# A change to a kernel

A Trainium2 kernel in Tile. Each change is traced through the code before it is run; then its result is given, and at the end why.

## The inputs

From the reference program:

~~~python
D_MODEL = 1024
BATCH = 1
SEQ = 1024
DEPTH = 2
PLE_DIM = 256
EPS = 1e-6
MLA_HEADS = 4
MLA_Q_RANK = 384
MLA_KV_RANK = 256
MLA_NOPE = 128
MLA_ROPE = 64
MLA_V = 128
MLA_WIDTH = MLA_HEADS * MLA_V
ROPE_THETA = 10000.0
Q_BLOCK = 128
GLA_HEADS = 4
GLA_DK = 64
GLA_DV = 128
GLA_WIDTH = GLA_HEADS * GLA_DV
GLA_GATE_RANK = 16
GLA_TAU = 16.0
GLA_CHUNK = 64
D_MIX = MLA_WIDTH + GLA_WIDTH
IN_SPLITS = (
    MLA_Q_RANK,
    MLA_KV_RANK,
    MLA_ROPE,
    MLA_WIDTH,
    GLA_HEADS * GLA_DK,
    GLA_HEADS * GLA_DK,
    GLA_WIDTH,
    GLA_GATE_RANK,
    GLA_GATE_RANK,
    GLA_WIDTH,
)
D_IN = sum(IN_SPLITS)
kernel_name = "hymba_mla_gla_bidir_encoder"
_drawn_inputs = setup_inputs
def setup_inputs(seed: int = 0) -> dict:
    key = jax.random.key(seed)
    ks = jax.random.split(key, 24)
    nrm = lambda k, shape, fan_in: jax.random.normal(k, shape, jnp.float32) * fan_in ** -0.5
    gain = lambda k, shape: 1.0 + 0.02 * jax.random.normal(k, shape, jnp.float32)
    L = DEPTH
    x = jax.random.normal(ks[0], (BATCH, SEQ, D_MODEL), jnp.float32)
    p = jax.random.normal(ks[1], (DEPTH, BATCH, SEQ, PLE_DIM), jnp.float32)
    offs = jax.random.randint(ks[2], (BATCH, 1), 0, 1024, dtype=jnp.int32)
    positions = offs + jnp.arange(SEQ, dtype=jnp.int32)[None, :]
    return {
        "x": x,
        "p": p,
        "positions": positions,
        "ln_mix": gain(ks[3], (L, D_MODEL)),
        "w_in": nrm(ks[4], (L, D_MODEL, D_IN), D_MODEL),
        "mla_q_norm": gain(ks[5], (L, MLA_Q_RANK)),
        "w_uq": nrm(ks[6], (L, MLA_Q_RANK, MLA_HEADS * (MLA_NOPE + MLA_ROPE)), MLA_Q_RANK),
        "mla_kv_norm": gain(ks[7], (L, MLA_KV_RANK)),
        "w_ukv": nrm(ks[8], (L, MLA_KV_RANK, MLA_HEADS * (MLA_NOPE + MLA_V)), MLA_KV_RANK),
        "gla_w_gate_fwd": nrm(ks[9], (L, GLA_GATE_RANK, GLA_HEADS * GLA_DK), GLA_GATE_RANK),
        "gla_b_gate_fwd": 0.1 * jax.random.normal(ks[10], (L, GLA_HEADS * GLA_DK), jnp.float32),
        "gla_w_gate_bwd": nrm(ks[11], (L, GLA_GATE_RANK, GLA_HEADS * GLA_DK), GLA_GATE_RANK),
        "gla_b_gate_bwd": 0.1 * jax.random.normal(ks[12], (L, GLA_HEADS * GLA_DK), jnp.float32),
        "gla_out_norm": gain(ks[13], (L, GLA_DV)),
        "w_out": nrm(ks[14], (L, D_MIX, D_MODEL), D_MIX),
        "ple_norm": gain(ks[15], (L, D_MODEL)),
        "w_ple_gate": nrm(ks[16], (L, D_MODEL, D_MODEL), D_MODEL),
        "w_ple_proj": nrm(ks[17], (L, PLE_DIM, D_MODEL), PLE_DIM),
        "final_norm": gain(ks[18], (D_MODEL,)),
    }
def setup_inputs(seed=0):
    import zlib
    import numpy as np
    out = dict(_drawn_inputs(seed))
    spreads = {}
    factors = {'ln_mix': 2.869,
     'mla_q_norm': 8.0,
     'mla_kv_norm': 8.0,
     'gla_b_gate_fwd': 3.733,
     'gla_b_gate_bwd': 3.884,
     'gla_out_norm': 5.47,
     'ple_norm': 195.749,
     'final_norm': 24.372}
    for name, (base, spread) in spreads.items():
        noise = np.random.default_rng([zlib.crc32(name.encode()), seed]).standard_normal(out[name].shape)
        drawn = base * np.exp(spread * noise) if base else spread * noise
        out[name] = __import__('jax').numpy.asarray(drawn.astype(out[name].dtype))
    for name, factor in factors.items():
        out[name] = (out[name] * factor).astype(out[name].dtype)
    return out
~~~

## The kernel

This version passes the check below.

~~~python
from contextlib import ExitStack
import numpy as np
import concourse.bass as bass
import concourse.tile as tile
from concourse import mybir
from concourse._compat import with_exitstack
from concourse.masks import make_identity
F32 = mybir.dt.float32
F32R = mybir.dt.float32r
I32 = mybir.dt.int32
U32 = mybir.dt.uint32
AF = mybir.ActivationFunctionType
ALU = mybir.AluOpType
AX = mybir.AxisListType
PSUM = bass.MemoryType.PSUM
P = 128
S = 1024
D = 1024
DEPTH = 2
HC = 512
EPS = 1e-6
NH = 4
CH = 64
NCH = S // CH
TAU = 16.0
SCALE = 192.0 ** -0.5
T_SMALL, T_GQ, T_GK, T_GV, T_CKV, T_CQ, T_GG, T_GA = 0, 1, 3, 5, 9, 11, 14, 18
N_IN = 22
TAIL = (slice(0, 736), slice(736, 1024))
KEEP = (4, 5, 6, 7)
V_LN, V_QN, V_KVN, V_ON, V_PN, V_BG, V_LAYER = 0, 8, 11, 13, 14, 22, 26
V_FIN = DEPTH * V_LAYER
V_INV = V_FIN + 8
NV = V_INV + 1
BUFS = (41, 3, 2, 5)
WTAG = "aux"
ORDER = ("K0 R0 Q0 G0+ Z0 V0 K1 S0 Z1 V1 O0 S1 Q1 D0 Z2 G1 G2 P0 O1 S2 C0 Z3 D1 C1 N0 D2 O2 S3 G3 M0 A0 O3 X0 A1 E0 A2 A3+ H0 k0 T0 s0 v0 H2 k1+ s1 k2 b0 H1 k3 s2 y1 b1 H3+ s3 b2 v1 s4 y0 y3 b3 y2 s5 b4 w0 w1+ s6 w2 b5 w3+ s7 w4 b6 w5+ s8 w6 w7 b7",
         "Q0 K0 Z0 V0 S0 Z1 V1 S1 Q1 K1 Z2 G0 O0 S2 G1 Z3 G2+ C0 O1 D0 O2 S3 G3 C1 N0 D1 D2+ O3 M0 X0 A0 A1 E0 A2 k0 y2 H0 A3 T0 s0 v0 H3 k1+ s1 H1 b0 H2 s2 k2 b1 s3 y0 k3+ b2 v1 s4 y3 y1 b3 s5 b4 w0 w1+ s6 w2+ b5 w3 s7 w4 b6 w5+ s8 w6+ w7 b7")
ENG = dict(at="V", qi="V", qb="P", og="P", gate="P", sq="V", kT="A", put="A", o="A", ple="A", hadd="V")
TCKW = {"schedule_with_timeline_sim": True}
@with_exitstack
def hybrid_encoder(ctx: ExitStack, tc: tile.TileContext, xT, pT, pos, vecs, w_in, wq, wk, wv,
                   wz, w_out, w_gate, w_proj, outT, dbg=None):
    nc = tc.nc
    dbg = dbg or {}
    cp = ctx.enter_context(tc.tile_pool(name="const", bufs=1))
    wp = ctx.enter_context(tc.tile_pool(name="wp", bufs=2))
    rp = ctx.enter_context(tc.tile_pool(name="rp", bufs=BUFS[0]))
    sp = ctx.enter_context(tc.tile_pool(name="sp", bufs=BUFS[1]))
    pp = ctx.enter_context(tc.tile_pool(name="pp", bufs=2, space=PSUM))
    def dram(shape, name):
        return tc.dram_tile(shape, F32, name=name)
    ident = cp.tile([P, P], F32, name="ident")
    make_identity(nc, ident)
    ones = cp.tile([P, 1], F32, name="ones")
    nc.vector.memset(ones, 1.0)
    ones_r = cp.tile([P, P], F32R, name="ones_r")
    nc.vector.memset(ones_r.bitcast(F32), 1.0)
    mask = cp.tile([P, 2, CH], F32, name="mask")
    wide = cp.tile([P, P], F32, name="wide")
    for d, sgn in ((0, 1), (1, -1)):
        nc.vector.memset(wide, 1.0)
        nc.gpsimd.affine_select(out=wide, in_=wide, pattern=[[sgn, P]], compare_op=ALU.is_ge,
                                fill=0.0, base=0, channel_multiplier=-sgn)
        for half in (slice(0, CH), slice(CH, P)):
            nc.vector.tensor_copy(mask[half, d], wide[half, half])
    rmask = cp.tile([P, S], mybir.dt.bfloat16, name="rmask")
    nc.gpsimd.memset(rmask, 1.0)
    nc.gpsimd.memset(rmask.rearrange("p (n c) -> p n c", c=CH)[:, :, 0:1], 0.0)
    vec = cp.tile([P, NV], F32, name="vec")
    def bank2(tag="mm"):
        return pp.tile([P, 2, HC], F32, tag=tag, name="ps")
    def on(site):
        return {"P": nc.gpsimd, "V": nc.vector}[ENG[site]]
    def copy(site, dst, src):
        if ENG[site] == "A":
            nc.scalar.activation(dst, src, AF.Copy)
        else:
            nc.vector.tensor_copy(dst, src)
    other = [False]
    first = [True]
    def pick(tag):
        return {"mm": "aux", "aux": "mm"}[tag] if other[0] else tag
    def flat(t):
        return t.rearrange("p a b -> p (a b)")
    def st(shape=(P, S), dt=F32, name="st"):
        return sp.tile(list(shape), dt, tag="st", name=name)
    def mt(dt=F32, name="mt"):
        return rp.tile([P, S], dt, tag="r", name=name)
    def dump(name, ap):
        if name in dbg:
            nc.sync.dma_start(dbg[name], ap)
    def split(hi, lo, src, scale=None):
        if scale is not None:
            nc.scalar.activation(hi, src, AF.Copy, scale=scale)
            nc.vector.scalar_tensor_tensor(lo, src, scale, hi.bitcast(F32), op0=ALU.mult, op1=ALU.subtract)
            return
        nc.scalar.activation(hi, src, AF.Copy)
        nc.vector.tensor_tensor(lo, src, hi.bitcast(F32), op=ALU.subtract)
    def split_gain(hi, lo, src, g):
        nc.scalar.activation(hi, src, AF.Copy, scale=g)
        nc.vector.scalar_tensor_tensor(lo, src, g, hi.bitcast(F32), op0=ALU.mult, op1=ALU.subtract)
    def load_split(src, n, dst=None):
        raw = wp.tile([P, HC], F32, tag="wr", name="wr", bufs=BUFS[2])
        hi, lo = dst or (wp.tile([P, HC], F32R, tag=t, name=t, bufs=BUFS[3]) for t in ("wh", "wl"))
        with tc.high_priority():
            nc.sync.dma_start(raw[:, :n], src)
        nc.scalar.activation(hi[:, :n], raw[:, :n], AF.Copy)
        if first[0]:
            nc.gpsimd.tensor_tensor(lo[:, :n], raw[:, :n], hi[:, :n].bitcast(F32), op=ALU.subtract)
        else:
            nc.scalar.activation(lo[:, :n], raw[:, :n], AF.Copy, scale=-1.0)
            nc.gpsimd.dma_start(lo[:, :n], src, accum_op=ALU.add)
        return hi, lo
    def load_w8(src, keep=False):
        ops = []
        if keep:
            whole = mt(F32R, "kwh"), mt(F32R, "kwl")
        for half in range(2):
            c = slice(half * HC, (half + 1) * HC)
            hi, lo = load_split(src[:, c], HC, [t[:, c] for t in whole] if keep else None)
            ops += [(hi[:, k * P:(k + 1) * P], lo[:, k * P:(k + 1) * P]) for k in range(4)]
        return ops
    def mm3(ps, ws, xs):
        n = len(ws)
        for i, ((wh, wl), (xh, xl)) in enumerate(zip(ws, xs)):
            for j, (a, b) in enumerate(((wh, xh), (wl, xh), (wh, xl))):
                for c in range(2):
                    nc.tensor.matmul(ps[:, c, :], lhsT=a, rhs=b[:, c * HC:(c + 1) * HC],
                                     start=(i == 0 and j == 0), stop=(i == n - 1 and j == 2))
    def rstd(acc, width, n=S, tmp=st, res=mt, col=None):
        if isinstance(acc, tuple):
            mat, parts = ones_r.bitcast(F32), acc
        else:
            mat, parts = ones_r, (tmp(dt=F32R, name="sqh"), tmp(dt=F32R, name="sql"))
            split(parts[0][:, :n], parts[1][:, :n], acc)
        ps = flat(bank2("aux"))
        for c in range(0, n, HC):
            w = slice(c, min(c + HC, n))
            for i, part in enumerate(parts):
                nc.tensor.matmul(ps[:, w], lhsT=mat, rhs=part[:, w], start=(i == 0), stop=(i == len(parts) - 1))
        r = res(name="rstd")
        nb = n // 32
        nc.vector.transpose(r[:, :n], ps[:, :n])
        a = cp.tile([P, 32], F32, tag="nwa", name="nwa", bufs=2)[:, :nb]
        y = cp.tile([P, 32], F32, tag="nwy", name="nwy", bufs=2)[:, :nb]
        t = cp.tile([P, 32], F32, tag="nwt", name="nwt", bufs=2)[:, :nb]
        nc.vector.tensor_scalar(a, r[:, :n].rearrange("p (b i) -> p b i", i=32)[:, :, 0], 0.5 / width, 0.5 * EPS,
                                op0=ALU.mult, op1=ALU.add)
        nc.vector.tensor_scalar(y.bitcast(I32), a.bitcast(I32), 1, None, op0=ALU.arith_shift_right)
        nc.vector.tensor_scalar(y.bitcast(I32), y.bitcast(I32), -1.0, float(0x5F3759DF - 2 ** 22 - 2 ** 31),
                                op0=ALU.mult, op1=ALU.add)
        for _ in range(3):
            nc.vector.tensor_tensor(t, y, y, op=ALU.mult)
            nc.vector.tensor_tensor(t, t, a, op=ALU.mult)
            nc.vector.scalar_tensor_tensor(y, t, -1.5, y, op0=ALU.add, op1=ALU.mult)
        if col is not None:
            for g in range(4):
                nc.vector.tensor_copy(col[g * 32:(g + 1) * 32], y.rearrange("p (b g) -> p g b", g=4)[g * 32:(g + 1) * 32, g])
        nc.vector.transpose(r[:, :n], y.unsqueeze(2).to_broadcast((P, nb, 32)))
        return r
    class SquareSum:
        def __init__(self):
            self.acc = None
        def add(self, t, eng=None):
            if self.acc is None:
                self.acc = mt(name="acc")
                nc.scalar.activation(self.acc, t, AF.Square)
            else:
                q = st(name="sq")
                nc.scalar.activation(q, t, AF.Square)
                (eng or on("sq")).tensor_tensor(self.acc, self.acc, q, op=ALU.add)
    projd = [dram([8, P, S], f"projd{i}") for i in range(DEPTH)]
    h1d = dram([8, P, S], "h1d")
    cosd = dram([32, S], "cosd")
    sind = dram([32, S], "sind")
    def ple_projection(i):
        ops = []
        for k in range(2):
            raw = st(name="praw")
            hi, lo = mt(F32R, name="ph"), mt(F32R, name="pl")
            n = HC if (i, k) == (0, 0) else S
            for c in range(0, S, n):
                with ExitStack() as first:
                    if n == HC:
                        first.enter_context(tc.high_priority())
                    nc.sync.dma_start(raw[:, c:c + n], pT[i, k][:, c:c + n])
                split(hi[:, c:c + n], lo[:, c:c + n], raw[:, c:c + n])
            ops.append((hi, lo))
        for g in range(4):
            hi, lo = load_split(w_proj[i, g], HC)
            for c in range(2):
                ps = bank2()
                mm3(ps, [(hi[:, (k * 2 + c) * P:(k * 2 + c + 1) * P],
                          lo[:, (k * 2 + c) * P:(k * 2 + c + 1) * P]) for k in range(2)], ops)
                o = st(name="po")
                copy("ple", o, flat(ps))
                nc.sync.dma_start(projd[i][g * 2 + c], o)
    def rotary_tables():
        n = S // 4
        work = mt(name="rot")
        kk, ang, *rs = (work[:, i * n:(i + 1) * n] for i in range(4))
        posi = kk.bitcast(I32)
        for b in range(4):
            nc.sync.dma_start(posi[b * 32:(b + 1) * 32], pos[:, b * n:(b + 1) * n].to_broadcast((32, n)))
        nc.vector.tensor_copy(ang, posi)
        nc.vector.tensor_scalar(ang, ang, vec[:, V_INV:V_INV + 1], None, op0=ALU.mult)
        MAGIC = 12582912.0
        TWO_PI = 2.0 * np.pi
        C1 = 6.28125
        C2 = float(np.float32(np.round((TWO_PI - C1) * 2 ** 20) / 2 ** 20))
        C3 = float(np.float32(TWO_PI - C1 - C2))
        for r, dst, quarter in zip(rs, (sind, cosd), (0.0, 0.25)):
            nc.vector.tensor_scalar(kk, ang, 1.0 / TWO_PI, quarter, op0=ALU.mult, op1=ALU.add)
            nc.vector.tensor_scalar(kk, kk, MAGIC, None, op0=ALU.add)
            nc.vector.tensor_scalar(kk, kk, -MAGIC, None, op0=ALU.add)
            nc.vector.scalar_tensor_tensor(r, kk, -C1, ang, op0=ALU.mult, op1=ALU.add)
            nc.vector.scalar_tensor_tensor(r, kk, -C2, r, op0=ALU.mult, op1=ALU.add)
            nc.vector.scalar_tensor_tensor(r, kk, -C3, r, op0=ALU.mult, op1=ALU.add)
            if quarter:
                nc.vector.tensor_scalar(r, r, float(np.pi / 2), None, op0=ALU.add)
            nc.vector.tensor_scalar(r, r, 3.1415925, -3.1415925, op0=ALU.min, op1=ALU.max)
            nc.scalar.activation(r, r, AF.Sin)
            for b in range(4):
                nc.sync.dma_start(dst[:, b * n:(b + 1) * n], r[b * 32:(b + 1) * 32])
    ple_projection(0)
    nc.sync.dma_start(vec, vecs)
    xs = []
    sq = SquareSum()
    for k in range(8):
        raw = mt(name="xraw")
        nc.sync.dma_start(raw, xT[k])
        hi, lo = mt(F32R, "x0h"), mt(F32R, "x0l")
        split_gain(hi, lo, raw, vec[:, V_LN + k:V_LN + k + 1])
        sq.add(raw, nc.gpsimd if k % 2 else nc.vector)
        xs.append((hi, lo))
    for L in range(DEPTH):
        vb = L * V_LAYER
        def gv(off, j):
            return vec[:, vb + off + j:vb + off + j + 1]
        gad = dram([4, P, S], f"gad{L}")
        ygd = dram([4, P, S], f"ygd{L}")
        rc = cp.tile([P, 8], F32, tag="rc", name="rc", bufs=2)
        r_x = rstd(sq.acc, D, col=rc)
        afb = mt(name="afb").rearrange("p (d t c) -> p d t c", d=2, c=CH)
        nc.gpsimd.memset(afb, 0.0)
        wzr = st(name="wzr")[0:32, 0:HC]
        wzt = mt(F32R, name="wzt")[:, 0:HC]
        nc.sync.dma_start(wzr, wz[L])
        nc.scalar.activation(wzt[0:32], wzr, AF.Copy)
        nc.scalar.activation(wzt[32:64], wzr, AF.Copy)
        nc.vector.tensor_tensor(wzt[64:96], wzr, wzt[0:32].bitcast(F32), op=ALU.subtract)
        def in_tile(t, tag="mm"):
            ps = bank2(pick(tag))
            mm3(ps, load_w8(w_in[L, t]), xs)
            return ps
        def in_small():
            ps = in_tile(T_SMALL)
            o = mt(name="small")
            nc.vector.tensor_tensor(o[0:32], flat(ps)[0:32], r_x[0:32], op=ALU.mult)
            lr = mt(F32R, name="lr")
            nc.scalar.activation(lr[0:32], o[0:32], AF.Copy)
            nc.vector.tensor_tensor(lr[32:64], o[0:32], lr[0:32].bitcast(F32), op=ALU.subtract)
            nc.scalar.activation(lr[64:96], o[0:32], AF.Copy)
            nc.vector.tensor_tensor(o[64:128], flat(ps)[64:128], r_x[64:128], op=ALU.mult)
            return o, lr
        def in_qk(t, j, scale, tag="mm"):
            ps = flat(in_tile(t + j, tag))
            pair = (mt(name="gqk0"), mt(name="gqk1"))
            for o, own, other in ((pair[0], slice(0, CH), slice(CH, P)), (pair[1], slice(CH, P), slice(0, CH))):
                nc.vector.scalar_tensor_tensor(o[own], ps[own], scale, r_x[own], op0=ALU.mult, op1=ALU.mult)
                nc.sync.dma_start(o[other], o[own])
            return pair
        def in_v(pair):
            ps = [flat(bank2(tag)).rearrange("p (t c) -> p t c", c=2 * P) for tag in ("mm", "aux")]
            for b in range(4):
                src = w_in[L, T_GV + 2 * pair + b // 2]
                hi, lo = load_split(src[:, (b % 2) * HC:(b % 2 + 1) * HC], HC)
                for k in (2 * b, 2 * b + 1):
                    c = slice((k % 2) * 2 * P, (k % 2 + 1) * 2 * P)
                    for t in range(8):
                        tok = slice(t * P, (t + 1) * P)
                        for n, (x_, w_) in enumerate(((xs[k][0], hi), (xs[k][0], lo), (xs[k][1], hi))):
                            nc.tensor.matmul(ps[t // 4][:, t % 4, :], lhsT=x_[:, tok], rhs=w_[:, c],
                                             start=(k == 0 and n == 0 and t % 2 == 0),
                                             stop=(k == 7 and n == 2 and t % 2 == 1))
            res = []
            for half in range(2):
                v = mt(name="gv").rearrange("p (t c) -> p t c", c=2 * P)
                nc.vector.tensor_tensor(v, ps[half], rc[:, half * 4:half * 4 + 4].unsqueeze(2).to_broadcast((P, 4, 2 * P)),
                                        op=ALU.mult)
                res.append(v)
            return [[res[t // 4][:, t % 4, h * P:(h + 1) * P] for t in range(8)] for h in range(2)]
        def in_gate(t, j, tile=st):
            ps = in_tile(t + j)
            o = tile(name="gate")
            nc.vector.tensor_tensor(o, flat(ps), r_x, op=ALU.mult)
            nc.scalar.activation(o, o, AF.Silu)
            return o
        def in_ga(j):
            nc.sync.dma_start(gad[j], in_gate(T_GA, j))
        def gla_decay(h, q2, k2):
            ps = bank2("aux")
            for c in range(2):
                nc.tensor.matmul(ps[:, c, :], lhsT=wzt[0:96, h * P:(h + 1) * P], rhs=lr[0:96, c * HC:(c + 1) * HC],
                                 start=True, stop=True)
            z, a = mt(name="z"), mt(name="a")
            bg = gv(V_BG, h)
            nc.scalar.activation(z, flat(ps), AF.Identity, bias=bg)
            nc.scalar.activation(a, flat(ps), AF.Abs, bias=bg)
            nc.scalar.activation(a, a, AF.Exp, scale=-1.0)
            nc.scalar.activation(a, a, AF.Ln, bias=1.0)
            nc.vector.scalar_tensor_tensor(z, z, 0.0, a, op0=ALU.min, op1=ALU.subtract)
            b = mt(name="b")
            nc.vector.tensor_tensor_scan(b[0:CH], rmask[0:CH], z[0:CH], 0.0, op0=ALU.mult, op1=ALU.add)
            nc.vector.tensor_tensor_scan(b[CH:P, ::-1], rmask[CH:P], z[CH:P, ::-1], 0.0, op0=ALU.mult, op1=ALU.add)
            b3 = b.rearrange("p (n c) -> p n c", c=CH)
            ref = cp.tile([P, NCH], F32, tag="ref", name="ref", bufs=2)
            last = cp.tile([P, NCH], F32, tag="last", name="last", bufs=2)
            for rows, ri, li in ((slice(0, CH), CH // 2 - 1, CH - 1), (slice(CH, P), CH // 2, 0)):
                nc.vector.tensor_copy(ref[rows], b3[rows, :, ri])
                nc.vector.tensor_copy(last[rows], b3[rows, :, li])
            d = mt(name="d")
            nc.vector.tensor_tensor(d.rearrange("p (n c) -> p n c", c=CH), b3,
                                    ref.unsqueeze(2).to_broadcast((P, NCH, CH)), op=ALU.subtract)
            nc.vector.tensor_tensor(ref, last, ref, op=ALU.subtract)
            nc.scalar.activation(ref, ref, AF.Exp, scale=1.0 / TAU)
            nc.scalar.activation(last, last, AF.Exp, scale=1.0 / TAU)
            beta, alpha = ref, last
            qi = mt(name="qi")
            nc.scalar.activation(qi, d, AF.Exp, scale=1.0 / TAU)
            nc.scalar.activation(d, d, AF.Exp, scale=-1.0 / TAU)
            nc.scalar.activation(b, b, AF.Exp, scale=1.0 / TAU)
            nc.vector.tensor_tensor(d, d, k2, op=ALU.mult)
            nc.vector.tensor_tensor(k2.rearrange("p (n c) -> p n c", c=CH), d.rearrange("p (n c) -> p n c", c=CH),
                                    beta.unsqueeze(2).to_broadcast((P, NCH, CH)), op=ALU.mult)
            on("qi").tensor_tensor(qi, qi, q2, op=ALU.mult)
            on("qb").tensor_tensor(b, b, q2, op=ALU.mult)
            return qi, d, b, k2, alpha
        def gla_state(h, v, dec):
            qi, ki, qb, ks_, alpha = dec
            fp = flat(bank2("aux"))
            for t in range(8):
                nc.tensor.transpose(out=fp[:, t * P:(t + 1) * P], in_=ks_[:, t * P:(t + 1) * P], identity=ident)
            kT = mt(name="kT")
            copy("kT", kT, fp)
            kT = kT.rearrange("p (a b) -> p a b", b=P)
            s0, s1 = (mt(name=n).rearrange("p (n c) -> p n c", c=P) for n in ("s0", "s1"))
            nc.gpsimd.memset(s0[0:CH, 0, :], 0.0)
            nc.gpsimd.memset(s1[CH:P, 7, :], 0.0)
            for half in range(2):
                pu = bank2("aux")
                for j in range(8):
                    c = half * 8 + j
                    rows = slice((c % 2) * CH, (c % 2) * CH + CH)
                    nc.tensor.matmul(pu[:, j % 2, (j // 2) * P:(j // 2 + 1) * P], lhsT=kT[rows, c // 2, :],
                                     rhs=v[c // 2][rows], start=True, stop=True)
                u4 = pu.rearrange("p b (n c) -> p n b c", c=P)
                def put(dst, src):
                    copy("put", dst, src)
                if half == 0:
                    put(s0[0:CH, 1:7, :].rearrange("p (n b) c -> p n b c", b=2), u4[0:CH, 0:3])
                    put(s0[0:CH, 7, :], u4[0:CH, 3, 0, :])
                    put(s1[0:CH, 0, :], u4[0:CH, 3, 1, :])
                    put(s0[CH:P, 0, :], u4[CH:P, 0, 1, :])
                    put(s0[CH:P, 1:7, :].rearrange("p (n b) c -> p n b c", b=2), u4[CH:P, 1:4])
                else:
                    put(s1[CH:P, 1:7, :].rearrange("p (n b) c -> p n b c", b=2), u4[CH:P, 1:4])
                    put(s1[CH:P, 0, :], u4[CH:P, 0, 1, :])
                    put(s0[CH:P, 7, :], u4[CH:P, 0, 0, :])
                    put(s1[0:CH, 1:7, :].rearrange("p (n b) c -> p n b c", b=2), u4[0:CH, 0:3])
                    put(s1[0:CH, 7, :], u4[0:CH, 3, 0, :])
            def state(c):
                return (s0, s1)[c // 8][:, c % 8, :]
            for c in range(1, NCH - 1):
                e = NCH - 1 - c
                for rows, m, n in ((slice(0, CH), c, c + 1), (slice(CH, P), e, e - 1)):
                    nc.vector.scalar_tensor_tensor(state(n)[rows], state(m)[rows], alpha[rows, m:m + 1],
                                                   state(n)[rows], op0=ALU.mult, op1=ALU.add)
            fa = bank2("aux")
            for t in range(8):
                for d in range(2):
                    rows = slice(d * CH, (d + 1) * CH)
                    for b in range(2):
                        c = slice((2 * t + b) * CH, (2 * t + b + 1) * CH)
                        nc.tensor.matmul(fa[b * CH:(b + 1) * CH, d, t * CH:(t + 1) * CH], lhsT=ki[rows, c],
                                         rhs=qi[rows, c], start=True, stop=True)
            nc.vector.copy_predicated(afb, mask.bitcast(U32).unsqueeze(2).to_broadcast((P, 2, 8, CH)),
                                      fa.rearrange("p d (t c) -> p d t c", c=CH))
            at = mt(name="at")[:, :HC]
            on("at").tensor_tensor(at.rearrange("p (t c) -> p t c", c=CH), afb[:, 0], afb[:, 1], op=ALU.add)
            return state, at
        def gla_out(h, v, qb, state, at, gg):
            fo = bank2("aux")
            halves = (slice(0, CH), slice(CH, P))
            for n in range(NCH):
                c = slice(n // 2 * CH, (n // 2 + 1) * CH)
                for w in halves:
                    nc.tensor.matmul(fo[w, n % 2, c], lhsT=state(n)[:, w], rhs=qb[:, n * CH:(n + 1) * CH],
                                     start=(n < 2), stop=False)
            for t in range(8):
                c = slice(t * CH, (t + 1) * CH)
                for b, rows in enumerate(halves):
                    for w in halves:
                        nc.tensor.matmul(fo[w, b, c], lhsT=v[t][rows, w], rhs=at[rows, c],
                                         start=False, stop=(t == 7))
            fo = fo.rearrange("p b (t c) -> p b t c", c=CH)
            def spread(t):
                return t.rearrange("p (t b c) -> p b t c", b=2, c=CH)
            o, o2 = mt(name="o"), mt(name="o2")
            copy("o", spread(o), fo)
            nc.scalar.activation(spread(o2), fo, AF.Square)
            r = rstd(o2, P, tmp=mt)
            nc.vector.scalar_tensor_tensor(o, o, gv(V_ON, 0), r, op0=ALU.mult, op1=ALU.mult)
            on("og").tensor_tensor(o, o, gg, op=ALU.mult)
            nc.sync.dma_start(ygd[h], o)
        def latent_tile(t, s2, tile=mt):
            ps = in_tile(t)
            o = tile(name="craw")
            nc.vector.tensor_tensor(o, flat(ps), r_x, op=ALU.mult)
            s2.add(o)
            return o
        def latent_norm(raws, s2, off, width):
            r = rstd(s2.acc, width)
            res = []
            for j, raw in enumerate(raws):
                nc.vector.scalar_tensor_tensor(raw, raw, gv(off, j), r, op0=ALU.mult, op1=ALU.mult)
                hi, lo = mt(F32R, "ch"), mt(F32R, "cl")
                split(hi, lo, raw)
                res.append((hi, lo))
            return res
        small, lr = in_small()
        qk, dec, vals, sa, gg = {}, {}, {}, {}, {}
        raws, sums, lat = {"C": [], "D": []}, {"C": SquareSum(), "D": SquareSum()}, {}
        def step(what, i):
            if what == "Q":
                qk["q", i] = in_qk(T_GQ, i, 64.0 ** -0.5)
            elif what == "K":
                qk["k", i] = in_qk(T_GK, i, 1.0, "mm" if i else "aux")
            elif what == "Z":
                dec[i] = gla_decay(i, qk["q", i // 2][i % 2], qk["k", i // 2][i % 2])
            elif what == "V":
                vals[2 * i], vals[2 * i + 1] = in_v(i)
            elif what == "S":
                sa[i] = gla_state(i, vals[i], dec[i])
            elif what == "O":
                gla_out(i, vals[i], dec[i][2], *sa[i], gg[i])
            elif what == "G":
                gg[i] = in_gate(T_GG, i, mt)
            elif what in "CD":
                raws[what].append(latent_tile((T_CKV if what == "C" else T_CQ) + i, sums[what]))
            elif what == "N":
                lat["C"] = latent_norm(raws["C"], sums["C"], V_KVN, 256)
            elif what == "M":
                lat["D"] = latent_norm(raws["D"], sums["D"], V_QN, 384)
            elif what == "A":
                in_ga(i)
            elif what == "R":
                rotary_tables()
            elif what == "P":
                ple_projection(1)
            elif what == "X":
                q_pairs()
            elif what == "E":
                rotary_key()
            elif what == "H":
                q_head(i)
            elif what == "T":
                rotary_queries()
        def q_tile(j, tag):
            hi, lo = load_split(wq[L, j], 3 * P)
            ps = bank2(pick(tag))
            mm3(ps, [(hi[:, k * P:(k + 1) * P], lo[:, k * P:(k + 1) * P]) for k in range(3)], lat["D"])
            return ps
        xx, ksl, qn, qs = [], [], {}, []
        def q_pairs():
            xx.extend((q_tile(NH, "aux"), q_tile(NH + 1, "aux")))
            cs = mt(name="cos"), mt(name="sin")
            for t, src in zip(cs, (cosd, sind)):
                for b in range(4):
                    nc.sync.dma_start(t[b * 32:(b + 1) * 32], src)
            xx.extend(cs)
        def rotary_key():
            cos, sin = xx[2:]
            t1, t2 = mt(name="t1"), mt(name="t2")
            k1, k2 = slice(64, 96), slice(96, 128)
            nc.vector.tensor_tensor(t1[0:32], small[k1], cos[k1], op=ALU.mult)
            nc.vector.tensor_tensor(t2[0:32], small[k2], sin[k2], op=ALU.mult)
            nc.vector.tensor_tensor(t1[32:64], small[k1], sin[k1], op=ALU.mult)
            nc.vector.tensor_tensor(t2[32:64], small[k2], cos[k2], op=ALU.mult)
            nc.vector.tensor_tensor(t1[0:32], t1[0:32], t2[0:32], op=ALU.subtract)
            nc.vector.tensor_tensor(t1[32:64], t1[32:64], t2[32:64], op=ALU.add)
            ks, kl = mt(F32R, "ks"), mt(F32R, "kl")
            nc.scalar.activation(ks[0:64], t1[0:64], AF.Copy)
            nc.scalar.activation(ks[64:128], t1[0:64], AF.Copy)
            for half in (slice(0, 64), slice(64, 128)):
                nc.vector.tensor_tensor(kl[half], t1[0:64], ks[0:64].bitcast(F32), op=ALU.subtract)
            ksl.extend((ks, kl))
        def q_head(h):
            ps = q_tile(h, "mm")
            qh, ql = mt(F32R, "qh"), mt(F32R, "ql")
            split(qh, ql, flat(ps), SCALE)
            qn[h] = (qh, ql)
        def rotary_queries():
            cos, sin = xx[2:]
            rot = []
            for j in range(2):
                t1, t2 = mt(name="t1"), mt(name="t2")
                nc.vector.tensor_tensor(t1, flat(xx[0]), sin if j else cos, op=ALU.mult)
                nc.vector.tensor_tensor(t2, flat(xx[1]), cos if j else sin, op=ALU.mult)
                nc.vector.tensor_tensor(t1, t1, t2, op=ALU.add if j else ALU.subtract)
                hi, lo = mt(F32R, "rh"), mt(F32R, "rl")
                split(hi, lo, t1, SCALE)
                rot.append((hi, lo))
            qs.extend(mt(F32R, "qs") for h in range(NH))
            for h in range(NH):
                for j in range(2):
                    for part, base in zip(rot[j], (0, 64)):
                        nc.sync.dma_start(qs[h][base + 32 * j:base + 32 * j + 32].bitcast(F32),
                                          part[h * 32:(h + 1) * 32].bitcast(F32))
        ym = {}
        def make_k(h):
            hi, lo = load_split(wk[L, h], 2 * P)
            ps = bank2(pick("mm"))
            mm3(ps, [(hi[:, k * P:(k + 1) * P], lo[:, k * P:(k + 1) * P]) for k in range(2)], lat["C"])
            kh, kll = mt(F32R, "kh"), mt(F32R, "kll")
            split(kh, kll, flat(ps))
            return kh, kll
        def make_v(pair):
            hi, lo = load_split(wv[L, pair], 4 * P)
            ckv = lat["C"]
            vs = []
            for half in range(2):
                ps = flat(bank2(pick("mm"))).rearrange("p (t c) -> p t c", c=2 * P)
                for tt in range(4):
                    t = half * 4 + tt
                    tc_ = slice(t * P, (t + 1) * P)
                    n = 0
                    for k in range(2):
                        kc = slice(k * 2 * P, (k + 1) * 2 * P)
                        for a, b in ((ckv[k][0], hi), (ckv[k][1], hi), (ckv[k][0], lo)):
                            nc.tensor.matmul(ps[:, tt, :], lhsT=a[:, tc_], rhs=b[:, kc],
                                             start=(n == 0), stop=(n == 5))
                            n += 1
                vh, vl = mt(F32R, "vh"), mt(F32R, "vl")
                split(vh, vl, ps.rearrange("p t c -> p (t c)"))
                vs.append((vh, vl))
            return [[[x[:, (t % 4) * 2 * P + j * P:(t % 4) * 2 * P + (j + 1) * P] for x in vs[t // 4]]
                     for t in range(8)] for j in range(2)]
        def score_rows(h, c, b, part):
            (kh, kll), (ks, kl) = kk[h], ksl
            qb = slice((4 * c + b) * P, (4 * c + b + 1) * P)
            qh, ql = (t[:, qb] for t in qn[h])
            qr = qs[h][:, qb]
            ps = bank2("mm" if (h, c) == (0, 0) and b > 1 else "aux")
            for j in range(2):
                kc = slice(j * HC, (j + 1) * HC)
                ops = ((qh, kh), (ql, kh), (qh, kll), (qr, ks), (qr, kl))
                for n, (a, x) in enumerate(ops):
                    nc.tensor.matmul(ps[:, j, :], lhsT=a, rhs=x[:, kc], start=(n == 0), stop=(n == len(ops) - 1))
            top, sums, es = part
            m = top[:, b:b + 1]
            e = mt(name="sc")
            with tc.high_priority():
                nc.vector.tensor_reduce(m, flat(ps), axis=AX.X, op=ALU.max, negate=True)
                nc.scalar.activation(e, flat(ps), AF.Exp, bias=m, accum_out=sums[:, b:b + 1])
            nc.vector.reciprocal(sums[:, b:b + 1], sums[:, b:b + 1])
            nc.gpsimd.tensor_scalar(e, e, sums[:, b:b + 1], None, op0=ALU.mult)
            es.append(e)
        def new_part():
            return (cp.tile([P, 4], F32, tag="top", name="top", bufs=3),
                    cp.tile([P, 4], F32, tag="sums", name="sums", bufs=4), [])
        def turn(part, pc, halves):
            ps = bank2("mm")
            for j in range(2):
                kt = slice((2 * pc + j) * P, (2 * pc + j + 1) * P)
                for b, e in enumerate(part[2]):
                    nc.tensor.transpose(out=ps[:, j, b * P:(b + 1) * P], in_=e[:, kt], identity=ident)
            hi, lo = mt(F32R, "eh"), mt(F32R, "el")
            split(hi, lo, flat(ps))
            halves.append((hi, lo))
        def attend(h, c, part, halves, vv):
            cs = slice(c * HC, (c + 1) * HC)
            if c == 0:
                ym[h] = mt(name="ym")
            po = bank2("mm")
            ops = []
            for pc, (hi, lo) in enumerate(halves):
                for j in range(2):
                    vh, vl = vv[2 * pc + j]
                    w = slice(j * HC, (j + 1) * HC)
                    ops += [(vh, hi[:, w]), (vl, hi[:, w]), (vh, lo[:, w])]
            for n, (a, b) in enumerate(ops):
                nc.tensor.matmul(po[:, 0, :], lhsT=a, rhs=b, start=(n == 0), stop=(n == len(ops) - 1))
            g = st(name="oq")[:, :HC]
            nc.sync.dma_start(g, gad[h, :, cs])
            y = ym[h][:, cs]
            nc.vector.tensor_tensor(y, po[:, 0, :], g, op=ALU.mult)
        def w_part(w, half):
            hi, lo = load_split(w[:, half * HC:(half + 1) * HC], HC)
            return [(hi[:, k * P:(k + 1) * P], lo[:, k * P:(k + 1) * P]) for k in range(4)]
        def out_part(t, half, tag):
            ps = bank2(pick(tag))
            mm3(ps, w_part(w_out[L, t], half), ys[4 * half:4 * half + 4])
            if t in hs:
                old = hs[t]
            else:
                old = st(name="hold")
                nc.sync.dma_start(old, xT[t] if L == 0 else h1d[t])
                hs[t] = mt(name="h")
            nc.vector.tensor_tensor(hs[t], flat(ps), old, op=ALU.add)
            return hs[t]
        hs = {}
        kk, vs, pending = {}, [], {}
        ys = [None] * 8
        for w in ORDER[L].split():
            u = int(w[1])
            other[0] = w.endswith("+")
            h, c = divmod(u, 2)
            if w == "Q0":
                first[0] = False
            if w[0].isupper():
                step(w[0], u)
            elif w[0] == "k":
                kk[u] = make_k(u)
            elif w[0] == "v":
                vs += make_v(u)
            elif w[0] == "s":
                part, halves = new_part(), []
                for b in range(4):
                    if u < 8:
                        score_rows(h, c, b, part)
                    if u:
                        turn(pending[u - 1][0], b, pending[u - 1][1])
                pending[u] = part, halves
            elif w[0] == "b":
                attend(h, c, *pending.pop(u), vs[h])
            elif w[0] == "y":
                raw = st(name="yraw")
                nc.sync.dma_start(raw, ygd[u])
                hi, lo = mt(F32R, "yh"), mt(F32R, "yl")
                split(hi, lo, raw)
                ys[4 + u] = (hi, lo)
            elif w[0] == "w":
                out_part(u, 1, WTAG)
        other[0] = False
        for j in range(4):
            hi, lo = mt(F32R, "yh"), mt(F32R, "yl")
            split(hi, lo, ym[j])
            ys[j] = (hi, lo)
        gh = []
        sq = SquareSum()
        for t in range(8):
            if t not in hs:
                out_part(t, 1, "aux")
            h_ = out_part(t, 0, "mm")
            hi, lo = mt(F32R, "hh"), mt(F32R, "hl")
            split_gain(hi, lo, h_, gv(V_PN, t))
            sq.add(h_)
            gh.append((hi, lo))
        r_h = rstd(sq.acc, D)
        last_layer = L == DEPTH - 1
        if not last_layer:
            xs = []
            sq = SquareSum()
            for t in range(8):
                ps = bank2()
                mm3(ps, load_w8(w_gate[L, t]), gh)
                g = st(name="gt")
                nc.vector.tensor_tensor(g, flat(ps), r_h, op=ALU.mult)
                nc.scalar.activation(g, g, AF.Sigmoid)
                pj = st(name="pj")
                nc.sync.dma_start(pj, projd[L][t])
                on("gate").tensor_tensor(g, g, pj, op=ALU.mult)
                on("hadd").tensor_tensor(hs[t], hs[t], g, op=ALU.add)
                nc.sync.dma_start(h1d[t], hs[t])
                sq.add(hs[t])
                hi, lo = mt(F32R, "xh"), mt(F32R, "xl")
                g1 = vec[:, V_LAYER * (L + 1) + V_LN + t:V_LAYER * (L + 1) + V_LN + t + 1]
                split_gain(hi, lo, hs[t], g1)
                xs.append((hi, lo))
        else:
            kept, later = {}, []
            def finish(t, w, r, o=None):
                hw = hs[t][:, w]
                o = hw if o is None else o[:, :w.stop - w.start]
                nc.vector.scalar_tensor_tensor(o, hw, vec[:, V_FIN + t:V_FIN + t + 1], r, op0=ALU.mult, op1=ALU.mult)
                nc.sync.dma_start(outT[t][:, w], o)
            for w in TAIL:
                n = w.stop - w.start
                k = -(-n // HC)
                m = n // k
                def cut(t):
                    return t.rearrange("p (c m) -> p c m", m=m)
                last_block = w.stop == S
                acc = mt(name="acc")[:, :n]
                todo = [t for t in range(8) if t not in kept] + list(kept)
                for at, t in enumerate(todo):
                    ps = bank2("aux" if at % 2 else "mm")[:, :k, :m]
                    ws = kept[t] if t in kept else load_w8(w_gate[L, t], t in KEEP)
                    if t in KEEP:
                        kept[t] = ws
                    for i in range(8):
                        for j, (a, b) in enumerate(((ws[i][0], gh[i][0]), (ws[i][1], gh[i][0]),
                                                    (ws[i][0], gh[i][1]))):
                            for c in range(k):
                                nc.tensor.matmul(ps[:, c, :], lhsT=a, rhs=cut(b[:, w])[:, c, :],
                                                 start=(i == 0 and j == 0), stop=(i == 7 and j == 2))
                    g = st(name="gt")[:, :n]
                    nc.vector.tensor_tensor(cut(g), ps, cut(r_h[:, w]), op=ALU.mult)
                    nc.scalar.activation(g, g, AF.Sigmoid)
                    pj = mt(name="pj")[:, :n]
                    nc.sync.dma_start(pj, projd[L][t][:, w])
                    nc.vector.tensor_tensor(g, g, pj, op=ALU.mult)
                    hw = hs[t][:, w]
                    nc.vector.tensor_tensor(hw, hw, g, op=ALU.add)
                    if at == 0:
                        nc.scalar.activation(acc, hw, AF.Square)
                    else:
                        nc.scalar.activation(g, hw, AF.Square)
                        if at < 7 or not last_block:
                            nc.vector.tensor_tensor(acc, acc, g, op=ALU.add)
                    if later:
                        finish(*later.pop(0), st(name="fin"))
                if last_block:
                    r = rstd((acc, g), D, n=n)
                    for t in todo:
                        finish(t, w, r[:, :n])
                else:
                    r = rstd(acc, D, n=n)
                    later = [(t, w, r[:, :n]) for t in todo]
def lay_out(x, p, positions, ln_mix, w_in, mla_q_norm, w_uq, mla_kv_norm, w_ukv, gla_w_gate_fwd,
            gla_b_gate_fwd, gla_w_gate_bwd, gla_b_gate_bwd, gla_out_norm, w_out, ple_norm,
            w_ple_gate, w_ple_proj, final_norm):
    A = lambda a: np.asarray(a)
    x, p, w_in, w_uq, w_ukv, w_out = A(x), A(p), A(w_in), A(w_uq), A(w_ukv), A(w_out)
    w_ple_gate, w_ple_proj = A(w_ple_gate), A(w_ple_proj)
    f32 = np.float32
    xT = np.ascontiguousarray(x[0].T).reshape(8, P, S)
    pT = np.ascontiguousarray(p[:, 0].transpose(0, 2, 1)).reshape(DEPTH, 2, P, S)
    pos = A(positions).reshape(1, S).astype(np.int32)
    def tiles(w, n):
        k, c = w.shape[0] // P, w.shape[1] // n
        return w.reshape(k, P, n, c).transpose(2, 1, 0, 3).reshape(n, P, k * c)
    o = np.cumsum([0, 384, 256, 64, 512, 256, 256, 512, 16, 16, 512])
    cols = {n: np.arange(o[i], o[i + 1]) for i, n in enumerate(
        ("cq", "ckv", "kr", "ga", "gq", "gk", "gv", "lf", "lb", "gg"))}
    perm = np.concatenate([cols[n] for n in ("gq", "gk", "gv", "ckv", "cq", "gg", "ga")])
    w_in_t = np.zeros((DEPTH, N_IN, P, 8 * P), f32)
    small = np.zeros((DEPTH, D, P), f32)
    small[:, :, :32] = w_in[:, :, np.concatenate([cols["lf"], cols["lb"]])]
    small[:, :, 64:] = w_in[:, :, cols["kr"]]
    wq_t = np.zeros((DEPTH, NH + 2, P, 3 * P), f32)
    wk_t = np.zeros((DEPTH, NH, P, 2 * P), f32)
    wv_t = np.zeros((DEPTH, 2, P, 4 * P), f32)
    wz = np.zeros((DEPTH, 32, NH * P), f32)
    wo_t = np.zeros((DEPTH, 8, P, 8 * P), f32)
    wg_t = np.zeros((DEPTH, 8, P, 8 * P), f32)
    wp_t = np.zeros((DEPTH, 4, P, 4 * P), f32)
    vecs = np.zeros((P, NV), f32)
    for i in range(DEPTH):
        w_in_t[i, 0:1] = tiles(small[i], 1)
        w_in_t[i, 1:] = tiles(w_in[i][:, perm], N_IN - 1)
        w_in_t[i, T_GV:T_GV + 4] = tiles(w_in[i][:, cols["gv"]], 2).reshape(2, P, 2, 8 * P).transpose(0, 2, 1, 3).reshape(
            4, P, 8 * P)
        u = w_uq[i].reshape(384, NH, 192)
        wq_t[i, :NH] = tiles(np.ascontiguousarray(u[:, :, :P]).reshape(384, NH * P), NH)
        wq_t[i, NH:NH + 1] = tiles(np.ascontiguousarray(u[:, :, P:P + 32]).reshape(384, P), 1)
        wq_t[i, NH + 1:] = tiles(np.ascontiguousarray(u[:, :, P + 32:]).reshape(384, P), 1)
        kv = w_ukv[i].reshape(256, NH, 2 * P)
        wk_t[i] = tiles(np.ascontiguousarray(kv[:, :, :P]).reshape(256, NH * P), NH)
        wv_t[i] = tiles(np.ascontiguousarray(kv[:, :, P:]).reshape(256, NH * P), 2)
        for h in range(NH):
            c = slice(h * CH, (h + 1) * CH)
            wz[i, 0:16, h * P:h * P + CH] = A(gla_w_gate_fwd)[i][:, c]
            wz[i, 16:32, h * P + CH:(h + 1) * P] = A(gla_w_gate_bwd)[i][:, c]
            vecs[0:CH, i * V_LAYER + V_BG + h] = A(gla_b_gate_fwd)[i][c]
            vecs[CH:P, i * V_LAYER + V_BG + h] = A(gla_b_gate_bwd)[i][c]
        wo_t[i] = tiles(w_out[i], 8)
        wg_t[i] = tiles(w_ple_gate[i], 8)
        wp_t[i] = tiles(w_ple_proj[i], 4)
        for off, g in ((V_LN, ln_mix), (V_QN, mla_q_norm), (V_KVN, mla_kv_norm), (V_ON, gla_out_norm),
                       (V_PN, ple_norm)):
            gg = A(g)[i].reshape(-1, P).T
            vecs[:, i * V_LAYER + off:i * V_LAYER + off + gg.shape[1]] = gg
    vecs[:, V_FIN:V_FIN + 8] = A(final_norm).reshape(8, P).T
    inv = (10000.0 ** (-np.arange(32) / 32)).astype(f32)
    vecs[:, V_INV] = np.tile(inv, 4)
    return dict(xT=xT, pT=pT, pos=pos, vecs=vecs, w_in=w_in_t, wq=wq_t, wk=wk_t, wv=wv_t, wz=wz,
                w_out=wo_t, w_gate=wg_t, w_proj=wp_t)
def kernel(**inputs):
    import concourse.bacc as bacc
    from concourse.bass_utils import run_bass_kernel_spmd
    arrays = {f"in_{k}": np.ascontiguousarray(v) for k, v in lay_out(**inputs).items()}
    nc = bacc.Bacc("TRN2", target_bir_lowering=False, num_devices=1)
    args = {k[3:]: nc.dram_tensor(k, v.shape, mybir.dt.from_np(v.dtype), kind="ExternalInput").ap()
            for k, v in arrays.items()}
    out = nc.dram_tensor("out_0", (8, P, S), F32, kind="ExternalOutput").ap()
    with tile.TileContext(nc, **TCKW) as tc:
        hybrid_encoder(tc, **args, outT=out)
    r = run_bass_kernel_spmd(nc, [arrays], core_ids=[0])
    got = r.results[0]["out_0"].reshape(D, S)
    return np.ascontiguousarray(got.T).reshape(1, S, D)
~~~

## The check

Each version is built for the chip and then run in the instruction-level simulator with its race detector on. The run must end, and the outputs must be finite and agree with the reference within bounds. A version can fail by a data race, a semaphore race, a deadlock, NaN or inf, wrong values, a read of memory that it has not written, or a refusal by the build. The simulator fills memory that was never written with NaN and refuses most reads of bytes that still belong to an earlier tile. Tile gives a tile its slot at its first write; tiles of one tag take their slots in the order in which the code first writes them, while other ready work may be reordered; a deadlock over slots is found when the kernel is built.

## Change 1, to the kernel above

~~~diff
--- before.py
+++ after.py
@@ -325,8 +325,9 @@
                                     ref.unsqueeze(2).to_broadcast((P, NCH, CH)), op=ALU.subtract)
             nc.vector.tensor_tensor(ref, last, ref, op=ALU.subtract)
             nc.scalar.activation(ref, ref, AF.Exp, scale=1.0 / TAU)
-            nc.scalar.activation(last, last, AF.Exp, scale=1.0 / TAU)
-            beta, alpha = ref, last
+            beta, alpha = ref, cp.tile([P, NCH], F32, tag="alpha", name="alpha", bufs=2)
+            nc.scalar.activation(alpha[0:CH], last[0:CH], AF.Exp, scale=1.0 / TAU)
+            nc.scalar.activation(alpha[CH:P, ::-1], last[CH:P], AF.Exp, scale=1.0 / TAU)
             qi = mt(name="qi")
             nc.scalar.activation(qi, d, AF.Exp, scale=1.0 / TAU)
             nc.scalar.activation(d, d, AF.Exp, scale=-1.0 / TAU)
@@ -346,8 +347,7 @@
             copy("kT", kT, fp)
             kT = kT.rearrange("p (a b) -> p a b", b=P)
             s0, s1 = (mt(name=n).rearrange("p (n c) -> p n c", c=P) for n in ("s0", "s1"))
-            nc.gpsimd.memset(s0[0:CH, 0, :], 0.0)
-            nc.gpsimd.memset(s1[CH:P, 7, :], 0.0)
+            nc.gpsimd.memset(s0[:, 0, :], 0.0)
             for half in range(2):
                 pu = bank2("aux")
                 for j in range(8):
@@ -358,25 +358,26 @@
                 u4 = pu.rearrange("p b (n c) -> p n b c", c=P)
                 def put(dst, src):
                     copy("put", dst, src)
+                def six(s, rows, step):
+                    return (s[rows, 1:7, :] if step > 0 else s[rows, 6:0:-1, :]).rearrange("p (n b) c -> p n b c", b=2)
+                f, w = slice(0, CH), slice(CH, P)
                 if half == 0:
-                    put(s0[0:CH, 1:7, :].rearrange("p (n b) c -> p n b c", b=2), u4[0:CH, 0:3])
-                    put(s0[0:CH, 7, :], u4[0:CH, 3, 0, :])
-                    put(s1[0:CH, 0, :], u4[0:CH, 3, 1, :])
-                    put(s0[CH:P, 0, :], u4[CH:P, 0, 1, :])
-                    put(s0[CH:P, 1:7, :].rearrange("p (n b) c -> p n b c", b=2), u4[CH:P, 1:4])
+                    put(six(s0, f, 1), u4[f, 0:3])
+                    put(s0[f, 7, :], u4[f, 3, 0, :])
+                    put(s1[f, 0, :], u4[f, 3, 1, :])
+                    put(s1[w, 7, :], u4[w, 0, 1, :])
+                    put(six(s1, w, -1), u4[w, 1:4])
                 else:
-                    put(s1[CH:P, 1:7, :].rearrange("p (n b) c -> p n b c", b=2), u4[CH:P, 1:4])
-                    put(s1[CH:P, 0, :], u4[CH:P, 0, 1, :])
-                    put(s0[CH:P, 7, :], u4[CH:P, 0, 0, :])
-                    put(s1[0:CH, 1:7, :].rearrange("p (n b) c -> p n b c", b=2), u4[0:CH, 0:3])
-                    put(s1[0:CH, 7, :], u4[0:CH, 3, 0, :])
+                    put(six(s0, w, -1), u4[w, 1:4])
+                    put(s0[w, 7, :], u4[w, 0, 1, :])
+                    put(s1[w, 0, :], u4[w, 0, 0, :])
+                    put(six(s1, f, 1), u4[f, 0:3])
+                    put(s1[f, 7, :], u4[f, 3, 0, :])
             def state(c):
                 return (s0, s1)[c // 8][:, c % 8, :]
             for c in range(1, NCH - 1):
-                e = NCH - 1 - c
-                for rows, m, n in ((slice(0, CH), c, c + 1), (slice(CH, P), e, e - 1)):
-                    nc.vector.scalar_tensor_tensor(state(n)[rows], state(m)[rows], alpha[rows, m:m + 1],
-                                                   state(n)[rows], op0=ALU.mult, op1=ALU.add)
+                nc.vector.scalar_tensor_tensor(state(c + 1), state(c), alpha[:, c:c + 1], state(c + 1),
+                                               op0=ALU.mult, op1=ALU.add)
             fa = bank2("aux")
             for t in range(8):
                 for d in range(2):
@@ -391,25 +392,23 @@
             on("at").tensor_tensor(at.rearrange("p (t c) -> p t c", c=CH), afb[:, 0], afb[:, 1], op=ALU.add)
             return state, at
         def gla_out(h, v, qb, state, at, gg):
-            fo = bank2("aux")
+            fo = flat(bank2("aux")), flat(bank2("aux"))
             halves = (slice(0, CH), slice(CH, P))
             for n in range(NCH):
-                c = slice(n // 2 * CH, (n // 2 + 1) * CH)
-                for w in halves:
-                    nc.tensor.matmul(fo[w, n % 2, c], lhsT=state(n)[:, w], rhs=qb[:, n * CH:(n + 1) * CH],
-                                     start=(n < 2), stop=False)
+                c = slice(n * CH, (n + 1) * CH)
+                for d, rows in enumerate(halves):
+                    for w in halves:
+                        nc.tensor.matmul(fo[d][w, c], lhsT=state(NCH - 1 - n if d else n)[rows, w], rhs=qb[rows, c],
+                                         start=(n % 8 == 0), stop=False)
             for t in range(8):
-                c = slice(t * CH, (t + 1) * CH)
                 for b, rows in enumerate(halves):
                     for w in halves:
-                        nc.tensor.matmul(fo[w, b, c], lhsT=v[t][rows, w], rhs=at[rows, c],
-                                         start=False, stop=(t == 7))
-            fo = fo.rearrange("p b (t c) -> p b t c", c=CH)
-            def spread(t):
-                return t.rearrange("p (t b c) -> p b t c", b=2, c=CH)
+                        nc.tensor.matmul(fo[b][w, (2 * t + b) * CH:(2 * t + b + 1) * CH], lhsT=v[t][rows, w],
+                                         rhs=at[rows, t * CH:(t + 1) * CH], start=False, stop=(t % 4 == 3))
             o, o2 = mt(name="o"), mt(name="o2")
-            copy("o", spread(o), fo)
-            nc.scalar.activation(spread(o2), fo, AF.Square)
+            copy("o", o, fo[0])
+            nc.vector.tensor_tensor(o, fo[1], o, op=ALU.add)
+            nc.scalar.activation(o2, o, AF.Square)
             r = rstd(o2, P, tmp=mt)
             nc.vector.scalar_tensor_tensor(o, o, gv(V_ON, 0), r, op0=ALU.mult, op1=ALU.mult)
             on("og").tensor_tensor(o, o, gg, op=ALU.mult)
~~~

### Trace

1. Hunks in order.
- `gla_decay`: `alpha` becomes a new `cp` tile, tag "alpha", [128,16] fp32, bufs=2. The backward half is written reversed, `alpha[CH:P, ::-1]`.
- `gla_state` memsets: the two half memsets become one over `s0[:, 0, :]`.
- `put` calls: the backward rows 64..127 are stored in reversed slot order through `six(s, w, -1)`.
- Recurrence: one 128-partition `scalar_tensor_tensor` per c instead of two 64-partition ones.
- `gla_out`: two "aux" PSUM tiles `fo[0]`, `fo[1]`, K=64 matmuls, new start/stop flags, then copy, add, square.

2. `alpha` values and slots. `alpha[w, j]` = exp(last[w, 15-j]/16), and both halves are written before any read. `last` is still read earlier by `tensor_tensor(ref, last, ref)` and is untouched. Can two slots deadlock? ORDER[0] runs Z0, S0, Z1, S1, Z2, S2, Z3, S3; ORDER[1] keeps the same alternation. `alpha` of Z(i) is last read in S(i), which the code writes before Z(i+1), so at most two are live. Growth is 2×64 bytes per partition, small. The reversed ScalarE output is an element step along the free dim; the Trainium skill does not say whether ScalarE takes a negative step there.

3. Backward layout. Old: state(e-1) = alpha[e]·state(e) + U_e, state(15)=0, slot n preloaded with U_{n+1}. New slot j holds old chunk 15-j, so slot j needs U_{16-j} and slot 0 needs zero. `s0[:, 0, :]` zeroes slot 0 for both halves. `u4[:, n, b]` is chunk half·8+2n+b.
- half 0: `s1[w, 7]` is slot 15, gets U_1. `s1[w, 6:0:-1]` is slots 14..9, gets `u4[w, 1:4]` = U_2..U_7. Slot 14 takes U_2, slot 9 takes U_7, as 16-j requires.
- half 1: `s0[w, 6:0:-1]` is slots 6..1, gets U_10..U_15. `s0[w, 7]` gets U_9, `s1[w, 0]` (slot 8) gets U_8.
Rows 64..127 cover slots 0..15; rows 0..63 are written as before, with `s1[f, 7]` last. Nothing is left unwritten. The split "(n b)" of a reversed slice gives steps -256 and -128 elements, within one partition's row.

4. Recurrence. c=1: state(2) = alpha[:,1]·state(1) + state(2); backward, slot 1 is chunk 14 and alpha[w,1] is old alpha[14], matching e=14. c=7 crosses from `s0` to `s1`, with chunk 8 and old alpha[8]. c=14: state(15) from slot 14, chunk 1, old alpha[1]. Both tensor inputs and the scalar start at partition 0. The arithmetic agrees.

5. `gla_out` slots. Tag "aux" has bufs=2 in `pp`; `fo[0]` and `fo[1]` take both slots, 2 banks each. Does `rstd` deadlock on its own `bank2("aux")`? `fo[0]` is last read by `copy("o", ...)`, `fo[1]` by the add, and neither depends on `rstd`, so both release first. Is another "aux" tile held across an O step? Only `xx` from X0 is held long, until T0, and X0 follows O3 in both orders. `in_v` releases its "aux" tile within its step. No slot cycle appears.

6. First matmul loop, indices. d=0 uses `state(n)[0:64, w]` with `qb[0:64, c]`; d=1 uses `state(15-n)[64:128, w]`, which is chunk n backward, with `qb[64:128, c]`. Columns n·64: n=0..7 fall in bank 0 of the tile, n=8..15 in bank 1. Row tile 0 writes only `fo[0]`, row tile 64 only `fo[1]`. `start=(n % 8 == 0)`: n=0 starts bank 0 for w=0..63 and for w=64..127 separately. The Trainium skill, "PSUM — Partial Sum Buffer", states that a start clears written-bits for the whole bank on the quadrants written, and a later matmul without start overwrites where the bit is clear. The two w halves are different quadrants, so they do not clear each other. n=1..7 overwrite fresh columns; n=8 starts bank 1. Every column of both tiles is written with its bit set.

7. Second loop. `fo[b][w, (2t+b)·64...]` with `rows` = half b. t=0,b=0: `fo[0]` columns 0..63, rows 0..63; t=0,b=1: `fo[1]` columns 64..127, rows 64..127; t=7,b=1: `fo[1]` columns 960..1023. Row tile again equals tile index, so the rule that different row tiles of one tiling mode must not write one bank × quadrant unordered is met: each row tile has its own tile. `at[rows, t·64...]` holds chunk 2t+b at rows b, and `v[t][rows]` holds the same tokens. Each intra term accumulates once, onto a set bit, at columns of chunk 2t+b. The sum `fo[0]+fo[1]` is forward + backward + intra, in natural token order, so dropping `spread` is right: the old spread also placed (b,t) at token (2t+b)·64.

8. Stop flags. Does a matmul accumulate after its group is closed? Bank 0 of `fo[b]` takes t=0..3 and `t % 4 == 3` stops at t=3, once per w; bank 1 takes t=4..7, (2·4+b)·64 ≥ 512, and stops at t=7. Each bank × quadrant pair is started once and stopped on its last matmul. The same page says the last flag has no effect on hardware. Both banks' groups close before the reads.

9. Evacuation. `copy("o", o, fo[0])` is ScalarE reading PSUM into SBUF. `tensor_tensor(o, fo[1], o)` on VectorE has one PSUM input and one SBUF input, which respects the one-PSUM-input limit; `o` is written by the copy first and Tile orders the two through the tile. ScalarE and VectorE now touch different PSUM tiles. `Square` reads `o` after the add and before the in-place scale, ordered by Tile through `o`. Rounding changes only by the order of fp32 additions.

10. Waits lost with removed code. The memset of `s1[CH:P, 7]` is replaced by a `put` into those bytes. The old single tile with K=128 matmuls is gone; bank sharing across row tiles is closed in steps 6 and 7. TensorE first writes `fo[0]` then `fo[1]`, the code order; `fo[1]` waits only for earlier "aux" tiles such as `fa`, whose readers come earlier in the code.

11. Weighing. Layout, recurrence, PSUM bits and slots all check. The riskiest new accesses are the row-tiled matmuls into `fo`, closed by `fo[d]` and `fo[b]` being indexed by the same variable as `rows`, and the reversed ScalarE writes, whose acceptance by the build is the remaining doubt, followed by a slot deadlock from holding both "aux" slots. The forecast is a pass.

Verdict before the run: it passes the check (chance of passing: 77 in 100).

### Result

The version passed the check. It also gave the right result on a Trainium2 chip.

## Why change 1 passed

A near version failed with a data race:

~~~text
PsumBankConflict: PSUM bank conflict (core 0): PE WRITE(ps_1364) and the earlier PE WRITE(ps_1364) both use PSUM bank 7, partitions 0-31, and nothing orders them: the earlier instruction is PE instruction #787 and engine PE is only synchronized with PE instructions through #626. PSUM collision: two Tensor Engine matmuls from different row tiles (stationary operands at SBUF partitions 64 and 0, tiling mode 64x64) write the same PSUM bank quadrant (partitions 0-63 and 0-63) without ordering. The PE array runs different row tiles of one tiling mode concurrently; on trn2 this is NRT error 1004 (PSUM_COLLISION) at 4 or more fp32 columns per matmul and silently wrong sums at 1-2 columns.
[cut]
~~~

From that version to this one:

~~~diff
--- before.py
+++ after.py
@@ -393,25 +393,21 @@
             return state, at
         def gla_out(h, v, qb, state, at, gg):
-            fo = bank2("aux")
+            fo = flat(bank2("aux")), flat(bank2("aux"))
             halves = (slice(0, CH), slice(CH, P))
-            for i in range(NCH):
+            for n in range(NCH):
+                c = slice(n * CH, (n + 1) * CH)
                 for d, rows in enumerate(halves):
-                    n = (i + 9) % NCH if d else i
-                    c = slice(n // 2 * CH, (n // 2 + 1) * CH)
                     for w in halves:
-                        nc.tensor.matmul(fo[w, n % 2, c], lhsT=state(NCH - 1 - n if d else n)[rows, w],
-                                         rhs=qb[rows, n * CH:(n + 1) * CH], start=(i == 0), stop=False)
+                        nc.tensor.matmul(fo[d][w, c], lhsT=state(NCH - 1 - n if d else n)[rows, w], rhs=qb[rows, c],
+                                         start=(n % 8 == 0), stop=False)
             for t in range(8):
-                c = slice(t * CH, (t + 1) * CH)
                 for b, rows in enumerate(halves):
                     for w in halves:
-                        nc.tensor.matmul(fo[w, b, c], lhsT=v[t][rows, w], rhs=at[rows, c],
-                                         start=False, stop=(t == 7))
-            fo = fo.rearrange("p b (t c) -> p b t c", c=CH)
-            def spread(t):
-                return t.rearrange("p (t b c) -> p b t c", b=2, c=CH)
+                        nc.tensor.matmul(fo[b][w, (2 * t + b) * CH:(2 * t + b + 1) * CH], lhsT=v[t][rows, w],
+                                         rhs=at[rows, t * CH:(t + 1) * CH], start=False, stop=(t % 4 == 3))
             o, o2 = mt(name="o"), mt(name="o2")
-            copy("o", spread(o), fo)
-            nc.scalar.activation(spread(o2), fo, AF.Square)
+            copy("o", o, fo[0])
+            nc.vector.tensor_tensor(o, fo[1], o, op=ALU.add)
+            nc.scalar.activation(o2, o, AF.Square)
             r = rstd(o2, P, tmp=mt)
             nc.vector.scalar_tensor_tensor(o, o, gv(V_ON, 0), r, op0=ALU.mult, op1=ALU.mult)
~~~

The fragile place is the first matmul loop of `gla_out`. With the backward state in reversed slots, each chunk needs two K=64 matmuls per `w`, from partitions 0 and 64. The deciding rule comes from the Trainium skill, "PSUM — Partial Sum Buffer", and the message agrees with it: different row tiles of one tiling mode must not write one bank × quadrant unordered. `fo = flat(bank2("aux")), flat(bank2("aux"))` with `fo[d]` and `fo[b]` keeps it, since the index that picks `rows` also picks the tile.

The near version kept one tile and wrote `fo[w, n % 2, c]` with `n = (i + 9) % NCH if d else i`. Within one i the row tiles use opposite banks, but d=1 at i=0 (n=9) and d=0 at i=1 (n=1) both write the tile's second bank. That is likely the pair in the message: `ps_1364`, bank 7, stationary operands at partitions 64 and 0, outputs on partitions 0-63. Each matmul writes 64 columns, above the 4 at which the message gives error 1004; that version on a chip is not run.

The original kernel also wrote `fo[w, n % 2, c]`, but with the full 128-row `state(n)[:, w]`, and its K=64 loop chose bank `b` by row half.

The trace in hindsight. Steps 6 and 7 decided it: row tile 0 writes only `fo[0]`, row tile 64 only `fo[1]`, and `start=(n % 8 == 0)` clears each bank × quadrant once, at n=0 and n=8. The result settles both doubts of step 11: the reversed ScalarE writes `alpha[CH:P, ::-1]` and `six(s, w, -1)` build and gave right values on the chip, and holding both "aux" slots builds without deadlock in both `ORDER` strings. Steps 5, 9 and 10 rested on Tile's slot release and ordering, whose code is not printed; the pass bears them out.

To carry over. When a change splits a K=128 matmul into K=64 matmuls from partitions 0 and 64, list the PSUM bank and quadrant that each row tile writes over the whole loop, including consecutive trips. Check that no bank × quadrant receives both row tiles unordered.
